# A change to a kernel

A Trainium2 kernel in Tile for eight cores. Each change is traced through the code before it is run; then its result is given, and at the end why.

## The inputs

From the reference program:

~~~python
D_MODEL = 1024
BATCH = 1
SEQ = 1024
DEPTH = 2
GRID_W = 64
Q_BLOCK = 128
HEAD_DIM = 64
EPS = 1e-6
ROPE_THETA = 10000.0
A_HEADS = 8
A_KV_HEADS = 2
A_GROUPS = A_HEADS // A_KV_HEADS
A_Q = A_HEADS * HEAD_DIM
A_KV = A_KV_HEADS * HEAD_DIM
A_OUT = A_Q
B_HEADS = 8
B_NOPE = 64
B_ROPE = 32
B_V = 64
B_Q_LORA = 256
B_KV_LORA = 128
B_OUT = B_HEADS * B_V
C_HEADS = 16
C_KV_HEADS = 4
C_GROUPS = C_HEADS // C_KV_HEADS
C_Q = C_HEADS * HEAD_DIM
C_KV = C_KV_HEADS * HEAD_DIM
WINDOW = 128
EVEN_IN = A_Q + 2 * A_KV + A_OUT + B_Q_LORA + B_KV_LORA + B_ROPE + B_OUT
EVEN_MIX = A_OUT + B_OUT
ODD_IN = C_Q + 2 * C_KV + C_Q
ODD_MIX = C_Q
N_EVEN = (DEPTH + 1) // 2
N_ODD = DEPTH // 2
kernel_name = "hybrid_gqa_mla_swa_adaln_encoder"
_drawn_inputs = setup_float32
def setup_float32(seed: int = 0) -> dict:
    key = jax.random.key(0)
    ks = jax.random.split(key, 20)
    f32 = jnp.float32
    nrm = lambda k, shape, s: jax.random.normal(k, shape, f32) * s
    gain = lambda k, shape: 1.0 + 0.02 * jax.random.normal(k, shape, f32)
    return {
        "x": nrm(ks[0], (BATCH, SEQ, D_MODEL), 1.0),
        "c": nrm(ks[1], (BATCH, D_MODEL), 1.0),
        "norm_w": gain(ks[2], (DEPTH, D_MODEL)),
        "ada_w": nrm(ks[3], (DEPTH, D_MODEL, 3 * D_MODEL), 0.02),
        "ada_b": nrm(ks[4], (DEPTH, 3 * D_MODEL), 0.02),
        "even_w_in": nrm(ks[5], (N_EVEN, D_MODEL, EVEN_IN), D_MODEL ** -0.5),
        "a_q_norm": gain(ks[6], (N_EVEN, HEAD_DIM)),
        "a_k_norm": gain(ks[7], (N_EVEN, HEAD_DIM)),
        "b_q_lora_norm": gain(ks[8], (N_EVEN, B_Q_LORA)),
        "b_kv_lora_norm": gain(ks[9], (N_EVEN, B_KV_LORA)),
        "b_w_uq": nrm(ks[10], (N_EVEN, B_Q_LORA, B_HEADS * (B_NOPE + B_ROPE)), B_Q_LORA ** -0.5),
        "b_w_uk": nrm(ks[11], (N_EVEN, B_KV_LORA, B_HEADS, B_NOPE), B_KV_LORA ** -0.5),
        "b_w_uv": nrm(ks[12], (N_EVEN, B_KV_LORA, B_HEADS, B_V), B_KV_LORA ** -0.5),
        "even_w_out": nrm(ks[13], (N_EVEN, EVEN_MIX, D_MODEL), EVEN_MIX ** -0.5),
        "odd_w_in": nrm(ks[14], (N_ODD, D_MODEL, ODD_IN), D_MODEL ** -0.5),
        "c_sink": nrm(ks[15], (N_ODD, C_HEADS), 0.5),
        "odd_w_out": nrm(ks[16], (N_ODD, ODD_MIX, D_MODEL), ODD_MIX ** -0.5),
        "final_norm": gain(ks[17], (D_MODEL,)),
    }
def setup_float32(seed=0):
    import zlib
    import numpy as np
    out = dict(_drawn_inputs(seed))
    spreads = {}
    factors = {'norm_w': 8.0,
     'ada_b': 4.305,
     'a_q_norm': 8.0,
     'a_k_norm': 8.0,
     'b_q_lora_norm': 8.0,
     'b_kv_lora_norm': 8.0,
     'b_w_uq': 3.52,
     'b_w_uk': 3.677,
     'c_sink': 8.0,
     'final_norm': 2.876}
    for name, (base, spread) in spreads.items():
        noise = np.random.default_rng([zlib.crc32(name.encode()), seed]).standard_normal(out[name].shape)
        drawn = base * np.exp(spread * noise) if base else spread * noise
        out[name] = __import__('jax').numpy.asarray(drawn.astype(out[name].dtype))
    for name, factor in factors.items():
        out[name] = (out[name] * factor).astype(out[name].dtype)
    return out
def setup_inputs():
    return {k: jnp.asarray(v).astype(jnp.bfloat16) for k, v in setup_float32(0).items()}
~~~

## The kernel

This version passes the check below. Parts that the changes do not touch are left out, as marked.

~~~python
from contextlib import ExitStack
import numpy as np
import concourse.bass as bass
from concourse import mybir
from concourse.kernels.custom_comms.operand import get_peer_info
from concourse.libnrt import PhysicalAddress, logical_to_physical_core_id
from concourse.masks import make_identity
BF = mybir.dt.bfloat16
F16 = mybir.dt.float16
F32 = mybir.dt.float32
F32R = mybir.dt.float32r
AF = mybir.ActivationFunctionType
AX = mybir.AxisListType
ALU = mybir.AluOpType
GRP = [list(range(8))]
EPS = 1e-6
NEG = -1.0e30
ALL = ("core_a", "core_b", "hbm")
def input_shard_spec():
    return {"x": (None, ALL, None), "ada_w": (None, None, ALL)}
def _tables():
    tok = np.arange(1024)
    row, col = tok // 64, tok % 64
    def cs(pos, dim):
        inv = (10000.0 ** (-np.arange(0, dim, 2, dtype=np.float32) / dim)).astype(np.float32)
        ang = pos.astype(np.float32)[:, None] * inv[None, :]
        return np.cos(ang).astype(np.float32), np.sin(ang).astype(np.float32)
    cr, sr = cs(row, 32)
    cc, sc = cs(col, 32)
# ... lines 30 to 41 left out
    dg = np.eye(128, dtype=np.float32)[:, None, :] * slopes[None, :, None]
    return rope, d, dg
def kernel(tc, ins, outs):
    nc = tc.nc
    out = outs[0]
    rope_np, d_np, dg_np = _tables()
    rope_t = nc.inline_tensor(rope_np, name="rope_tab")
    d_t = nc.inline_tensor(d_np.astype(mybir.dt.np(BF)), name="dist_tab")
    dg_t = nc.inline_tensor(dg_np.astype(mybir.dt.np(F16)), name="slope_tab")
    pid = nc.sync.partition_id()
    with ExitStack() as es:
        pool = es.enter_context(tc.tile_pool(name="sb", bufs=1))
        ps = es.enter_context(tc.tile_pool(name="ps", bufs=2, space=bass.MemoryType.PSUM))
        def T(shape, dt, name, bufs=1, tag=None):
            return pool.tile(shape, dt, name=name, bufs=bufs, tag=tag or name)
        def half():
            return ps.tile([128, 512], F32, name="half", tag="half", bufs=4)
        def ptb():
            return ps.tile([128, 1024], BF, name="ptb", tag="pt", bufs=2)
        def sm():
            return ps.tile([128, 512], F32, name="sm", tag="sm", bufs=2)
        def core(arm, rank):
            p = logical_to_physical_core_id(arm.logical - arm.logical % 8 + rank, arm.node_id_4)
            return PhysicalAddress.from_phys(p, node_id=arm.node_id_4)
        def send(cc, arm, rank, dst, src, sem):
            to = get_peer_info(arm.pa, core(arm, rank))
            cc.remote_dma(dst, src, remote_sem=sem, pid=to.peer_pid, routing_id=to.peer_routing_id,
                          dma_engine_mask=to.peer_dma_mask)
        def arrivals(arm, ranks):
            return sum(get_peer_info(core(arm, r), arm.pa).peer_dma_mask.bit_count() for r in ranks)
        def ring_exchange(win, snd):
            with tc.collective(replica_groups=GRP, shared_outs=[win[:]], sems=2, stream="ring") as cc:
                for arm in tc.SwitchCoreId([mybir.EngineType.Pool]):
                    me = arm.logical % 8
                    right, left = (me + 1) % 8, (me - 1) % 8
                    send(cc, arm, right, win[:, 0], snd[:], cc.sems[0])
                    send(cc, arm, left, win[:, 2], snd[:], cc.sems[1])
                    cc.wait_inc(cc.sems[0], arrivals(arm, [left]), acquire=[win[:]])
                    cc.wait_inc(cc.sems[1], arrivals(arm, [right]), acquire=[win[:]])
        def collect_on_0(ogt, og, yo):
            with tc.collective(replica_groups=GRP, shared_outs=[ogt[:]], sems=7, stream="out") as cc:
                for arm in tc.SwitchCoreId([mybir.EngineType.Pool]):
                    me = arm.logical % 8
                    if me:
                        for n in range(2):
                            cs_ = slice(n * 512, (n + 1) * 512)
                            send(cc, arm, 0, og[me - 1][:, cs_], yo[n][:], cc.sems[me - 1])
                    else:
                        cc.wait_entry_barrier(synchronizes=[ogt[:]])
                        for r in range(1, 8):
                            cc.wait_inc(cc.sems[r - 1], 2 * arrivals(arm, [r]), acquire=[og[r - 1]])
        def after(dmas, trig):
            dep = mybir.DependencyInfo(mybir.DependencyClass.Sync, mybir.DependencyReason.DATA)
            for d in dmas:
                tc.add_manual_dep(d.ins, trig.ins.name, dep, reason="hold bulk loads behind the exchange")
# ... lines 97 to 115 left out
        def w0load(a, b):
            return nc.sync.dma_start(out=w0[:, :, a:b], in_=w0s[:, :, a:b])
        w0load(512, 768)
        rope = T([128, 192], F32, "rope")
# ... lines 120 to 123 left out
        def load_q_side():
            w = [w0load(1280, 1696), w0load(0, 256), w0load(256, 512)]
            w.append(nc.sync.dma_start(out=wuqs[:], in_=ins["b_w_uq"][0].rearrange("(k p) (h d) -> p k h d", p=128, d=96)))
            w.append(nc.sync.dma_start(out=wuk[:], in_=ins["b_w_uk"][0].rearrange("c h d -> c (h d)")))
            return w
        wuk = T([128, 512], BF, "wuk")
        wuqs = T([128, 2, 8, 96], BF, "wuqs")
        wuq = T([128, 2, 512], BF, "wuq")
        wuv = T([128, 8, 64], BF, "wuv")
        wo0 = T([128, 8, 1024], BF, "wo0", tag="wo0")
        wo1 = T([128, 8, 1024], BF, "wo1")
        dist = T([128, 384], BF, "dist")
        def load_mid():
            w = [w0load(768, 1280), w0load(1696, 2208)]
            ada.append(T([128, 8, 384], BF, "ada1", tag="ada"))
            w.append(nc.sync.dma_start(out=ada[1][:], in_=ins["ada_w"][1].rearrange("(k p) f -> p k f", p=128)))
            w.append(nc.sync.dma_start(out=wuv[:], in_=ins["b_w_uv"][0]))
            v = ins["even_w_out"][0].rearrange("(k p) f -> p k f", p=128)
            for k in range(0, 8, 4):
                w.append(nc.sync.dma_start(out=wo0[:, k:k + 4], in_=v[:, k:k + 4]))
            return w
        def load_late():
            w = []
            w.append(nc.sync.dma_start(out=wo1[:], in_=ins["odd_w_out"][0].rearrange("(k p) f -> p k f", p=128)))
            w.append(nc.sync.dma_start(out=dist[:], in_=d_t[bass.ds(pid, 1)].rearrange("a p f -> (a p) f")))
            w.append(nc.sync.dma_start(out=sink[:], in_=ins["c_sink"][0].partition_broadcast(128)))
            w.append(nc.sync.dma_start(out=fnb[:], in_=ins["final_norm"][:].partition_broadcast(128)))
            return w
        ENG = mybir.EngineType
        ordered = ExitStack()
        ordered.enter_context(tc.manual_schedule(engines={ENG.PE, ENG.DVE, ENG.Activation, ENG.Pool}))
        idb = T([128, 128], BF, "idb")
        make_identity(nc, idb[:])
        nhalf = T([128, 8], F32, "nhalf")
        nc.gpsimd.memset(nhalf[:], -0.5)
        one32 = T([128, 128], F32, "one32")
        nc.gpsimd.memset(one32[:], 1.0)
        krp = T([128, 128], BF, "krp")
        nc.gpsimd.memset(krp[:], 0.0)
        idf = T([128, 128], F32, "idf")
        idh = T([128, 128], F16, "idh")
        ones = T([128, 2], F32R, "ones")
        def rstd(dst, ss, n):
            w = ss.shape[-1]
            t = T([128, w], F32, f"rs{n}_{w}", bufs=2)
            nc.vector.tensor_scalar(out=t[:], in0=ss, scalar1=1.0 / n, scalar2=EPS, op0=ALU.mult, op1=ALU.add)
            nc.gpsimd.tensor_tensor(out=dst, in0=t[:], in1=nhalf[:, :w], op=ALU.pow)
# ... lines 171 to 208 left out
        def ada_finish(l):
            nc.vector.tensor_tensor(out=mod[l][:], in0=modg[l][:].rearrange("p r t -> p (r t)"),
                                    in1=abT[:, 24 * l:24 * l + 24], op=ALU.add)
            nc.vector.scalar_tensor_tensor(out=sc[l][:], in0=mod[l][:, 8:16], scalar=1.0, in1=nwT[:, 8 * l:8 * l + 8],
                                           op0=ALU.add, op1=ALU.mult)
# ... lines 214 to 240 left out
        for p in range(4):
# ... lines 242 to 249 left out
            if p % 2 == 0:
                nc.vector.tensor_copy(hh[:, ks2], h32[:, ks2])
                nc.gpsimd.tensor_tensor(out=hl[:, ks2], in0=h32[:, ks2], in1=hh[:, ks2], op=ALU.subtract)
            else:
                nc.scalar.copy(hh[:, ks2], h32[:, ks2])
        for p in (1, 3):
            ks2 = slice(2 * p, 2 * p + 2)
            nc.vector.tensor_tensor(out=hl[:, ks2], in0=h32[:, ks2], in1=hh[:, ks2], op=ALU.subtract)
        def proj(dst, a, b, two):
            ks_ = [(k, h) for k in (0, 1, 4, 5, 2, 3, 6, 7) for h in ((hh, hl) if two else (hh,))]
            for i, (k, h) in enumerate(ks_):
                nc.tensor.matmul(dst, h[:, k], w0[:, k, a:b], start=i == 0, stop=i == len(ks_) - 1)
        sA = T([128, 640], BF, "sA")
        sB = T([128, 512], BF, "sB")
        gA = T([128, 8, 640], BF, "gA")
        gB = T([128, 8, 512], BF, "gB")
        pk, pva, pkv = half(), sm(), half()
        proj(pk[:, 0:128], 512, 640, True)
        proj(pva[:, 0:128], 640, 768, False)
        proj(pkv[:, 0:160], 1536, 1696, True)
        class Axial:
            def __init__(self, src, nh, c, s, name, bufs=1):
                self.src, self.nh, self.c, self.s = src, nh, c, s
                self.dst = T([128, nh, 64], F32, name + "f", bufs=bufs)
                self.t2 = T([128, nh, 64], F32, name + "t2", bufs=bufs)
            def products(self):
                nh = self.nh
                cb = self.c[:].rearrange("p (a f) -> p a f", a=1).broadcast_to([128, nh, 64])
                nc.vector.tensor_tensor(out=self.dst[:], in0=self.src.rearrange("p (h f) -> p h f", f=64), in1=cb, op=ALU.mult)
                s5 = self.src.rearrange("p (h r s e) -> p h r s e", r=2, s=2, e=16)
                t5 = self.t2[:].rearrange("p h (r s e) -> p h r s e", r=2, s=2)
                sb5 = self.s[:].rearrange("p (a r s e) -> p a r s e", a=1, r=2, s=2).broadcast_to([128, nh, 2, 2, 16])
                for j in range(2):
                    nc.vector.tensor_tensor(out=t5[:, :, :, j], in0=s5[:, :, :, 1 - j], in1=sb5[:, :, :, j], op=ALU.mult)
            def add(self):
                nc.vector.tensor_tensor(out=self.dst[:], in0=self.dst[:], in1=self.t2[:], op=ALU.add)
            def scale(self, r):
                rb = r.rearrange("p (h a) -> p h a", a=1).broadcast_to([128, self.nh, 64])
                nc.vector.tensor_tensor(out=self.dst[:], in0=self.dst[:], in1=rb, op=ALU.mult)
        def rope32(dst, src, nh, name):
            t2 = T([128, nh, 32], F32, name + "t2")
            ctb = rope[:, 128:160].rearrange("p (a f) -> p a f", a=1).broadcast_to([128, nh, 32])
            stb = rope[:, 160:192].rearrange("p (a f) -> p a f", a=1).broadcast_to([128, nh, 32])
            nc.vector.tensor_tensor(out=dst[:], in0=src, in1=ctb, op=ALU.mult)
            for j in range(2):
                nc.vector.tensor_tensor(out=t2[:, :, j * 16:(j + 1) * 16], in0=src[:, :, (1 - j) * 16:(2 - j) * 16],
                                        in1=stb[:, :, j * 16:(j + 1) * 16], op=ALU.mult)
            nc.vector.tensor_tensor(out=dst[:], in0=dst[:], in1=t2[:], op=ALU.add)
# ... lines 298 to 311 left out
        nc.scalar.activation(sA[:, 512:640].bitcast(F16), pva[:, 0:128], AF.Copy, scale=0.5)
        nc.scalar.copy(kp[:, 0:2, 64:128], kf[:])
        nc.scalar.copy(kp[:, 2:4, 64:128], kp[:, 2:4, 0:64])
        jk = T([128, 128], F32, "jk")
        sskv = T([128, 1], F32, "sskv")
        nc.scalar.activation(jk[:], pkv[:, 0:128], AF.Square, accum_out=sskv[:])
        pkT = ptb()
        for j in range(4):
            nc.tensor.transpose(pkT[:, j * 128:(j + 1) * 128], kp[:, j], idb[:])
        rkv = T([128, 1], F32, "rkv")
        rstd(rkv[:], sskv[:], 128)
        kr = T([128, 1, 32], F32, "kr")
        rope32(kr, pkv[:, 128:160].rearrange("p (a f) -> p a f", a=1), 1, "kr")
        nc.scalar.copy(sA[:, 256:512], pkT[:, 256:512])
        nc.vector.tensor_copy(sA[:, 0:256], pkT[:, 0:256])
        nc.vector.tensor_copy(krp[:, 0:32], kr[:, 0])
        nc.vector.tensor_tensor(out=krp[:, 64:96], in0=kr[:, 0], in1=krp[:, 0:32], op=ALU.subtract)
        nc.scalar.copy(krp[:, 32:64], kr[:, 0])
        kvn = T([128, 128], F32, "kvn")
        nc.vector.scalar_tensor_tensor(out=kvn[:], in0=pkv[:, 0:128], scalar=rkv[:], in1=gkv[:], op0=ALU.mult, op1=ALU.mult)
        qc, qs = gain_tabs(gq, "gq_", 0.125)
        pq = [None, None]
        pq[0] = half()
        proj(pq[0][:, 0:256], 0, 256, True)
        pkvT = sm()
        nc.tensor.transpose(pkvT[:, 0:128], kvn[:], idf[:])
        pkrT = ptb()
        nc.tensor.transpose(pkrT[:, 0:128], krp[:], idb[:])
        nc.scalar.copy(sB[:, 384:512].bitcast(F16), kvn[:])
        nc.scalar.copy(sB[:, 0:128], pkvT[:, 0:128])
        nc.vector.tensor_copy(sB[:, 256:384], pkrT[:, 0:128])
        nc.vector.tensor_tensor(out=sB[:, 128:256], in0=pkvT[:, 0:128], in1=sB[:, 0:128], op=ALU.subtract)
        with tc.collective(replica_groups=GRP, shared_outs=[gA[:], gB[:]], sems=2, stream="kv") as cc:
            incA = cc.remote_dma_broadcast_einops(gA[:], sA[:], remote_sem=cc.sems[0], repeat="R p f -> S p R f")
            incB = cc.remote_dma_broadcast_einops(gB[:], sB[:], remote_sem=cc.sems[1], repeat="R p f -> S p R f")
            trig_kv = cc.last_trigger
            cc.wait_inc(cc.sems[0], incA, acquire=[gA[:]])
            cc.wait_inc(cc.sems[1], incB, acquire=[gB[:]])
        after(load_mid(), trig_kv)
        gbc = {}
        def gate_row(l, tag, eng):
            gd = nc.dram_tensor(f"gate_row{l}", [8, 128], F32)
            pgr = sm()
            nc.tensor.transpose(pgr[0:8, 0:128], mod[l][:, 16:24], idf[:])
            grow = T([8, 128], F32, f"grow{l}")
            nc.vector.tensor_copy(grow[:], pgr[0:8, 0:128])
            eng.dma_start(out=gd[:, :], in_=grow[:])
            gbc[l] = T([128, 1024], F32, f"gbc{l}", tag=tag)
            return eng.dma_start(out=gbc[l][:], in_=gd[:, :].flatten().partition_broadcast(128))
        qT = T([128, 8, 128], BF, "qT")
        qps = {}
        def q_chain(g):
            src = pq[g][:, 0:256]
            sqq = T([128, 4, 64], F32, "sqq", bufs=2, tag="silu_t")
            nc.scalar.activation(sqq[:], src.rearrange("p (h f) -> p h f", f=64), AF.Square)
            ax = Axial(src, 4, qc, qs, "q", bufs=2)
            ssq = T([128, 4], F32, "ssq", bufs=2)
            rq = T([128, 4], F32, "rq", bufs=2)
            nc.vector.tensor_reduce(out=ssq[:], in_=sqq[:], op=ALU.add, axis=AX.X)
            rstd(rq[:], ssq[:], 64)
            ax.products()
            ax.add()
            ax.scale(rq[:])
            qp = qps[g] = T([128, 4, 2, 64], BF, "qp", bufs=2)
            nc.scalar.copy(qp[:, :, 0], ax.dst[:])
            nc.vector.tensor_tensor(out=qp[:, :, 1], in0=ax.dst[:], in1=qp[:, :, 0], op=ALU.subtract)
        def q_T(g):
            pqT = ptb()
            for h in range(4):
                nc.tensor.transpose(pqT[:, h * 128:(h + 1) * 128], qps[g][:, h].rearrange("p a f -> p (a f)"), idb[:])
            nc.scalar.copy(qT[:, 4 * g:4 * g + 4], pqT[:, 0:512].rearrange("p (h t) -> p h t", h=4))
        q_chain(0)
        pcq = half()
        proj(pcq[:, 0:256], 1280, 1536, True)
        gate_row(0, "fa", nc.sync)
        nc.gpsimd.tensor_copy(wuq[:].rearrange("p k (h d) -> p k h d", d=64), wuqs[:, :, :, 0:64])
        qrp = T([128, 8, 128], BF, "qrp")
        nc.gpsimd.memset(qrp[:, :, 96:128], 0.0)
        q_T(0)
        pq[1] = sm()
        proj(pq[1][:, 0:256], 256, 512, True)
        cqh = T([128, 2, 128], BF, "cqh")
        cql = T([128, 2, 128], BF, "cql")
        wukT = T([128, 4, 128], BF, "wukT")
        qnh = T([128, 4, 128], BF, "qnh")
        qnl = T([128, 4, 128], BF, "qnl")
        qlh = T([128, 8, 128], BF, "qlh")
        qll = T([128, 8, 128], BF, "qll")
        qrT = T([128, 8, 128], BF, "qrT")
        cqn = T([128, 256], F32, "cqn")
        def cq_norm():
            jq = T([128, 256], F32, "jq")
            sscq = T([128, 1], F32, "sscq")
            nc.scalar.activation(jq[:], pcq[:, 0:256], AF.Square, accum_out=sscq[:])
            rcq = T([128, 1], F32, "rcq")
            rstd(rcq[:], sscq[:], 256)
            nc.vector.tensor_scalar(out=cqn[:], in0=pcq[:, 0:256], scalar1=rcq[:], scalar2=96.0 ** -0.5,
                                    op0=ALU.mult, op1=ALU.mult)
        def cq_T():
            pcT = sm()
            for k in range(2):
                nc.tensor.transpose(pcT[:, k * 128:(k + 1) * 128], cqn[:, k * 128:(k + 1) * 128], idf[:])
            for k in range(2):
                nc.scalar.activation(cqh[:, k], pcT[:, k * 128:(k + 1) * 128], AF.Copy, scale=glT[:, k:k + 1])
                nc.vector.scalar_tensor_tensor(out=cql[:, k], in0=pcT[:, k * 128:(k + 1) * 128], scalar=glT[:, k:k + 1],
                                               in1=cqh[:, k], op0=ALU.mult, op1=ALU.subtract)
        def uk_T():
            pwk = ptb()
            for j in range(4):
                nc.tensor.transpose(pwk[:, j * 128:(j + 1) * 128], wuk[:, j * 128:(j + 1) * 128], idb[:])
            nc.scalar.copy(wukT[:], pwk[:, 0:512].rearrange("p (j c) -> p j c", j=4))
        cqs = [(k, cx) for k in range(2) for cx in (cqh, cql)]
        def q_nope():
            pqn = sm()
            for j in range(4):
                for i, (k, cx) in enumerate(cqs):
                    nc.tensor.matmul(pqn[:, j * 128:(j + 1) * 128], wuq[:, k, j * 128:(j + 1) * 128], cx[:, k],
                                     start=i == 0, stop=i == 3)
            pqn3 = pqn[:].rearrange("p (j t) -> p j t", j=4)
            nc.scalar.copy(qnh[:], pqn3)
            nc.vector.tensor_tensor(out=qnl[:], in0=pqn3, in1=qnh[:], op=ALU.subtract)
        def q_rope():
            pqr = sm()
            for i, (k, cx) in enumerate(cqs):
                nc.tensor.matmul(pqr[:, 0:256], cx[:, k], wuqs[:, k, :, 64:96], start=i == 0, stop=i == 3)
            qr = T([128, 8, 32], F32, "qr")
            rope32(qr, pqr[:, 0:256].rearrange("p (h f) -> p h f", f=32), 8, "qr")
            nc.vector.tensor_copy(qrp[:, :, 0:32], qr[:])
            nc.gpsimd.tensor_copy(qrp[:, :, 64:96], qr[:])
            nc.vector.tensor_tensor(out=qrp[:, :, 32:64], in0=qr[:], in1=qrp[:, :, 0:32], op=ALU.subtract)
        def slot(h):
            return (h % 2) * 4 + h // 2
        def q_lat(e):
            pql = sm()
            r = slice(64 * e, 64 * e + 64)
            for j in range(4):
                for x, qn in enumerate((qnh, qnl)):
                    nc.tensor.matmul(pql[:, j * 128:(j + 1) * 128], wukT[r, j], qn[r, j], start=x == 0, stop=x == 1)
            pql3 = pql[:].rearrange("p (h t) -> p h t", h=4)
            nc.scalar.copy(qlh[:, 4 * e:4 * e + 4], pql3)
            nc.vector.tensor_tensor(out=qll[:, 4 * e:4 * e + 4], in0=pql3, in1=qlh[:, 4 * e:4 * e + 4], op=ALU.subtract)
        def qr_T():
            pqrT = ptb()
            for h in range(8):
                nc.tensor.transpose(pqrT[:, h * 128:(h + 1) * 128], qrp[:, h], idb[:])
            pq3 = pqrT[:].rearrange("p (h t) -> p h t", h=8)
            nc.scalar.copy(qrT[:, 0:4], pq3[:, 0:4])
            nc.vector.tensor_copy(qrT[:, 4:8], pq3[:, 4:8])
        def silu2(dst, src, name):
            t = T([128, 512], F32, "silu_t", bufs=2)
            nc.scalar.activation(t[:], src, AF.Tanh, scale=0.5)
            nc.vector.scalar_tensor_tensor(out=dst, in0=t[:], scalar=1.0, in1=src, op0=ALU.add, op1=ALU.mult)
        gate0 = T([128, 2, 512], F16, "gate0")
        def gate_proj(j):
            a = (768, 1696)[j]
            pg = sm()
            proj(pg[:], a, a + 512, False)
            silu2(gate0[:, j], pg[:], f"g{j}")
        def load_w1(row1):
            w1 = T([128, 8, 2560], BF, "w1", tag="w")
            w1s = ins["odd_w_in"][0].rearrange("(k p) f -> p k f", p=128)
            for a, b in ((1024, 1536), (0, 1024), (1536, 2560)):
                after([nc.sync.dma_start(out=w1[:, :, a:b], in_=w1s[:, :, a:b])], row1)
            return w1
        raw = T([128, 1024], F16, "raw")
        mix = T([128, 1024], F16, "mix")
# ... lines 478 to 485 left out
        def scores(i):
            pS = [half(), half()]
            P = Ps[i] = T([128, 1024], BF, "P", bufs=3)
            h = i % 8
            for n in range(2):
                o = pS[n][:]
                ks_ = slice(4 * n, 4 * n + 4)
                if i < 8:
                    g = h // 4
                    terms = [(qT[:, h], gA[:, ks_, (2 * x + g) * 128:(2 * x + g + 1) * 128]) for x in range(2)]
                else:
                    terms = [(qlh[:, slot(h)], gB[:, ks_, 0:128]), (qlh[:, slot(h)], gB[:, ks_, 128:256]),
                             (qll[:, slot(h)], gB[:, ks_, 0:128]), (qrT[:, h], gB[:, ks_, 256:384])]
                for t, (l_, r_) in enumerate(terms):
                    nc.tensor.matmul(o, l_, r_, start=t == 0, stop=t == len(terms) - 1)
                nc.vector.tensor_reduce(out=nm2[:, i, n:n + 1], in_=o, op=ALU.max, axis=AX.X, negate=True)
            nc.vector.tensor_tensor(out=nmx[:, i:i + 1], in0=nm2[:, i, 0:1], in1=nm2[:, i, 1:2], op=ALU.min)
            for n in range(2):
                cs_ = slice(n * 512, (n + 1) * 512)
                nc.scalar.activation(P[:, cs_], pS[n][:], AF.Exp, bias=nmx[:, i:i + 1], accum_out=sums[:, i, n:n + 1])
        def probs_T(i):
            pT = ptb()
            P = Ps.pop(i)
            PT = PTs[i] = T([128, 8, 128], BF, "PT", bufs=3)
            for k in range(8):
                nc.tensor.transpose(pT[:, k * 128:(k + 1) * 128], P[:, k * 128:(k + 1) * 128], idb[:])
            nc.vector.tensor_copy(PT[:, 0:4], pT[:, 0:512].rearrange("p (k t) -> p k t", k=4))
            nc.scalar.copy(PT[:, 4:8], pT[:, 512:1024].rearrange("p (k t) -> p k t", k=4))
        def values(i):
            PT = PTs.pop(i)
            h = i % 8
            nc.vector.tensor_tensor(out=den[:, i:i + 1], in0=sums[:, i, 0:1], in1=sums[:, i, 1:2], op=ALU.add)
            nc.vector.reciprocal(out=rec[:, i:i + 1], in_=den[:, i:i + 1])
            pO = pOs[i] = sm()
            if i < 8:
                g = h // 4
                for k in range(8):
                    nc.tensor.matmul(pO[:, 0:64], PT[:, k], gA[:, k, 512 + 64 * g:576 + 64 * g].bitcast(F16), start=k == 0, stop=k == 7)
                finish_head(i)
            else:
                for k in range(8):
                    nc.tensor.matmul(pO[:, 0:128], gB[:, k, 384:512].bitcast(F16), PT[:, k], start=k == 0, stop=k == 7)
                ol = T([128, 128], F16, "ol", bufs=2)
                nc.scalar.activation(ol[:], pO[:, 0:128], AF.Copy, scale=1.0 / 32)
                pOs[i] = (pO, ol)
        def finish_head(i):
            h = i % 8
            if i < 8:
                src = pOs.pop(i)[:, 0:64]
            else:
                pO, ol = pOs.pop(i)
                src = pO[:, 128:192]
                nc.tensor.matmul(src, ol[:], wuv[:, h], start=True, stop=True)
            nc.vector.tensor_scalar_mul(raw[:, i * 64:(i + 1) * 64], src, rec[:, i:i + 1])
        def gating(f):
            fs = slice(f * 128, (f + 1) * 128)
            eng = nc.vector if f == 7 else nc.gpsimd
            eng.tensor_tensor(out=mix[:, fs], in0=raw[:, fs], in1=gate0[:].rearrange("p a f -> p (a f)")[:, fs], op=ALU.mult)
        def ptb16():
            return ps.tile([128, 1024], F16, name="ptb16", tag="pt", bufs=2)
        def mix_chunk(m, mt, f, eng):
            pm = ptb16()
            nc.tensor.transpose(pm[:, 0:128], m[:, f * 128:(f + 1) * 128], idh[:])
            eng(mt[:, f], pm[:, 0:128])
        py = None
        wo0h, wo1h = wo0[:].bitcast(F16), wo1[:].bitcast(F16)
        def out0(f, n, last):
            for d in range(4 * n, 4 * n + 4):
                nc.tensor.matmul(py[n][:, d % 4 * 128:(d % 4 + 1) * 128], wo0h[:, f, d * 128:(d + 1) * 128], mT[:, f],
                                 start=False, stop=last, skip_group_check=True)
        def fold_pieces():
            for l, (w, wh) in enumerate(((wo0, wo0h), (wo1, wo1h))):
                for f in range(8):
                    for n in range(2):
                        cs_ = slice(n * 512, (n + 1) * 512)
                        nc.gpsimd.tensor_tensor(out=wh[:, f, cs_], in0=w[:, f, cs_], in1=gbc[l][:, cs_], op=ALU.mult)
                        yield
        folds = fold_pieces()
        def fold(n):
            for _ in range(n):
                next(folds, None)
        w1 = None
        dg = None
        def mod1_start():
            after(load_late(), ada_start(1))
        def mod1_finish():
            nonlocal w1, dg
            ada_finish(1)
            w1 = load_w1(gate_row(1, "fb", nc.sync))
            dg = T([128, 16, 128], F16, "dg", tag="hx")
            nc.sync.dma_start(out=dg[:], in_=dg_t[:, :, :])
        extras = {
            0: (lambda: q_chain(1), cq_norm),
            1: (lambda: q_T(1), cq_T, uk_T),
            2: (q_nope, q_rope),
            3: (lambda: q_lat(0), lambda: q_lat(1), qr_T),
            4: (lambda: gate_proj(0), lambda: nc.gpsimd.tensor_scalar_mul(wuv[:], wuv[:], 16.0)),
            6: (lambda: gate_proj(1), mod1_start),
            9: (mod1_finish,),
        }
        if True:
            done, queued, gated, chunks, chunks_ = set(), [], [], [], []
            N = len(order)
            scores(order[0])
            for t in range(N + 3):
                if t + 1 < N:
                    scores(order[t + 1])
                for piece in extras.get(t, ()):
                    piece()
                for f in chunks_:
                    mix_chunk(mix, mT, f, nc.scalar.copy)
                    queued.append(f)
                chunks_, chunks = chunks, []
                if t < N:
                    probs_T(order[t])
                if 0 <= t - 1 < N:
                    values(order[t - 1])
                    if order[t - 1] < 8:
                        done.add(order[t - 1])
                if 0 <= t - 2 < N and order[t - 2] >= 8:
                    finish_head(order[t - 2])
                    done.add(order[t - 2])
                if t == N:
                    py = [half(), half()]
                    for d in range(8):
                        nc.tensor.matmul(py[d // 4][:, d % 4 * 128:(d % 4 + 1) * 128], xb[:, d * 128:(d + 1) * 128], idb[:],
                                         start=d % 4 == 0, stop=False, skip_group_check=True)
                    early = list(queued)
                    for f in early:
                        for n in range(2):
                            out0(f, n, False)
                for f in range(8):
                    if t >= (6 if f < 4 else 8) and {2 * f, 2 * f + 1} <= done and f not in gated:
                        gating(f)
                        gated.append(f)
                        chunks.append(f)
                fold(0 if t < 7 else 2)
            for f in chunks_ + chunks:
                mix_chunk(mix, mT, f, nc.scalar.copy)
                queued.append(f)
            assert len(queued) == 8
            rest = queued[len(early):]
            x1T = T([128, 8, 128], F32, "x1T", tag="fa")
            sq1 = T([128, 8, 128], F32R, "sq1", tag="fc")
            u1 = T([128, 8, 128], F32, "u1", tag="fb")
            h1 = T([128, 8, 128], F16, "h1")
            pss = sm()
            for n in range(2):
                for f in rest:
                    out0(f, n, f == rest[-1])
                py4 = py[n][:].rearrange("p (k t) -> p k t", k=4)
                nc.scalar.activation(sq1[:, 4 * n:4 * n + 4], py4, AF.Square)
            for d in range(4):
                nc.vector.tensor_scalar_mul(u1[:, d], py[0][:, d * 128:(d + 1) * 128], sc[1][:, d:d + 1])
            for d in range(8):
                nc.tensor.matmul(pss[:, 0:2], sq1[:, d], ones[:, 0:2], start=d == 0, stop=d == 7)
            r1c = T([128, 1], F32, "r1c")
            rstd(r1c[:], pss[:, 0:1], 1024)
            for d in range(4, 8):
                nc.scalar.activation(u1[:, d], py[1][:, d % 4 * 128:(d % 4 + 1) * 128], AF.Copy, scale=sc[1][:, d:d + 1])
            dr1 = T([128, 128], F32, "dr1")
            nc.vector.tensor_scalar_mul(dr1[:], idf[:], r1c[:])
            nc.tensor.matmul(pss[:, 128:256], one32[:], dr1[:], start=True, stop=True)
            hn = T([128, 8, 128], F32, "hn", tag="fc")
            for n in range(4):
                ds_ = slice(2 * n, 2 * n + 2)
                r1b = pss[:, 128:256].rearrange("p (a t) -> p a t", a=1).broadcast_to([128, 2, 128])
                nc.vector.tensor_tensor(out=hn[:, ds_], in0=u1[:, ds_], in1=r1b, op=ALU.mult)
                nc.scalar.activation(h1[:, 2 * n], hn[:, 2 * n], AF.Identity, bias=mod[1][:, 2 * n:2 * n + 1])
                nc.vector.tensor_scalar_add(h1[:, 2 * n + 1], hn[:, 2 * n + 1], mod[1][:, 2 * n + 1:2 * n + 2])
            nc.scalar.copy(x1T[:, 0:4], py[0][:].rearrange("p (k t) -> p k t", k=4))
            nc.scalar.copy(x1T[:, 4:8], py[1][:].rearrange("p (k t) -> p k t", k=4))
        ordered.close()
        win = T([128, 3, 512], F16, "win")
        pk1 = sm()
        for j in range(2):
            for d in range(8):
                nc.tensor.matmul(pk1[:, j * 128:(j + 1) * 128], w1[:, d, 1024 + j * 128:1024 + (j + 1) * 128], h1[:, d],
                                 start=d == 0, stop=d == 7)
        for d in range(8):
            nc.tensor.matmul(pk1[:, 256:512], h1[:, d], w1[:, d, 1280:1536], start=d == 0, stop=d == 7)
        snd = T([128, 512], F16, "snd")
        nc.vector.tensor_copy(snd[:, 0:256], pk1[:, 0:256])
        nc.scalar.activation(snd[:, 256:512], pk1[:, 256:512], AF.Copy, scale=0.5)
        nc.gpsimd.tensor_copy(win[:, 1], snd[:])
        ring_exchange(win, snd)
        fold(32)
        q1 = T([128, 16, 128], F16, "q1", tag="ada")
        nc.gpsimd.memset(q1[:], 0.0)
        for j in range(8):
            pq1 = sm()
            for d in range(8):
                nc.tensor.matmul(pq1[:, 0:128], w1[:, d, j * 128:(j + 1) * 128], h1[:, d], start=d == 0, stop=d == 7)
            r = slice(64 * ((j // 2) % 2), 64 * ((j // 2) % 2) + 64)
            nc.scalar.activation(q1[r, 2 * j], pq1[0:64, 0:128], AF.Copy, scale=0.125)
            nc.vector.tensor_scalar_mul(q1[r, 2 * j + 1], pq1[64:128, 0:128], 0.125)
        gate1 = T([128, 2, 512], F16, "gate1")
        for j in range(2):
            pg = sm()
            for d in range(8):
                nc.tensor.matmul(pg[:], h1[:, d], w1[:, d, 1536 + j * 512:2048 + j * 512], start=d == 0, stop=d == 7)
            silu2(gate1[:, j], pg[:], f"gc{j}")
# ... lines 688 to 694 left out
        def scores1(j):
            pS = [half(), half()]
            P1 = P1s[j] = T([128, 2, 385], BF, "P1", bufs=3, tag="P")
            gg = j // 4
            for e in range(2):
                h = 2 * j + e
                o = pS[e][:, 0:384]
                nc.tensor.matmul(o, dg[:, h], dist[:], start=True, stop=False)
                nc.tensor.matmul(o, q1[:, h], win[:, :, gg * 128:(gg + 1) * 128], start=False, stop=True)
                nc.tensor.matmul(pS[e][:, 384:385], idb[:], sink[:, h:h + 1], start=True, stop=True,
                                 skip_group_check=True)
                nc.vector.tensor_reduce(out=nm1[:, h:h + 1], in_=pS[e][:, 0:385], op=ALU.max, axis=AX.X, negate=True)
            for e in range(2):
                h = 2 * j + e
                nc.scalar.activation(P1[:, e], pS[e][:, 0:385], AF.Exp, bias=nm1[:, h:h + 1], accum_out=sum1[:, h:h + 1])
        def probs1_T(j):
            pT = ptb()
            P1 = P1s.pop(j)
            for e in range(2):
                for b in range(3):
                    nc.tensor.transpose(pT[:, (3 * e + b) * 128:(3 * e + b + 1) * 128], P1[:, e, b * 128:(b + 1) * 128], idb[:])
            PT1 = PT1s[j] = T([128, 6, 128], BF, "PT1", bufs=3, tag="PT")
            nc.vector.tensor_copy(PT1[:, 0:4], pT[:, 0:512].rearrange("p (k t) -> p k t", k=4))
            nc.scalar.copy(PT1[:, 4:6], pT[:, 512:768].rearrange("p (k t) -> p k t", k=2))
        def values1(j):
            PT1 = PT1s.pop(j)
            hs = slice(2 * j, 2 * j + 2)
            nc.vector.reciprocal(out=rec1[:, hs], in_=sum1[:, hs])
            pO = sm()
            for e in range(2):
                g = j // 2
                for b in range(3):
                    nc.tensor.matmul(pO[:, e * 64:(e + 1) * 64], PT1[:, 3 * e + b], win[:, b, 256 + g * 64:320 + g * 64],
                                     start=b == 0, stop=b == 2)
            js = slice(j * 128, (j + 1) * 128)
            rb = rec1[:, hs].rearrange("p (e a) -> p e a", a=1).broadcast_to([128, 2, 64])
            nc.vector.tensor_tensor(out=raw1[:, js].rearrange("p (e f) -> p e f", e=2),
                                    in0=pO[:, 0:128].rearrange("p (e f) -> p e f", e=2), in1=rb, op=ALU.mult)
            eng = nc.vector if j == 7 else nc.gpsimd
            eng.tensor_tensor(out=mix1[:, js], in0=raw1[:, js], in1=gate1[:].rearrange("p a f -> p (a f)")[:, js], op=ALU.mult)
        ogt = T([128, 7, 1024], BF, "og", tag="wo0")
        og = [ogt[:, r] for r in range(7)]
        x2 = T([128, 1024], BF, "x2j", tag="junk")
        ss2 = T([128, 2], F32, "ss2")
        with tc.manual_schedule(engines={ENG.PE, ENG.DVE, ENG.Activation}):
            scores1(0)
            py1 = None
            for t in range(11):
                if t + 1 < 8:
                    scores1(t + 1)
                if t < 8:
                    probs1_T(t)
                if 3 <= t:
                    mix_chunk(mix1, mT1, t - 3, nc.scalar.copy)
                if 1 <= t < 9:
                    values1(t - 1)
                if t == 8:
                    py1 = [half(), half()]
                    for d in range(8):
                        nc.tensor.matmul(py1[d // 4][:, d % 4 * 128:(d % 4 + 1) * 128], x1T[:, d], idf[:], start=d % 4 == 0, stop=False,
                                         skip_group_check=True)
                    for f in range(5):
                        for n in range(2):
                            cs_ = slice(n * 512, (n + 1) * 512)
                            nc.tensor.matmul(py1[n][:], mT1[:, f], wo1h[:, f, cs_], start=False, stop=False, skip_group_check=True)
            for n in range(2):
                cs_ = slice(n * 512, (n + 1) * 512)
                for f in (5, 6, 7):
                    nc.tensor.matmul(py1[n][:], mT1[:, f], wo1h[:, f, cs_], start=False, stop=f == 7, skip_group_check=True)
                nc.scalar.activation(x2[:, cs_], py1[n][:], AF.Square, accum_out=ss2[:, n:n + 1])
            sst = T([128, 1], F32, "sst")
            nc.vector.tensor_tensor(out=sst[:], in0=ss2[:, 0:1], in1=ss2[:, 1:2], op=ALU.add)
# ... lines 767 to 780 left out
~~~

## The check

Each version is built for the chip and then run in the instruction-level simulator with its race detector on. The run must end, and the outputs must be finite and agree with the reference within bounds. A version can fail by a data race, a semaphore race, a deadlock, NaN or inf, wrong values, a read of memory that it has not written, or a refusal by the build. The simulator fills memory that was never written with NaN and refuses most reads of bytes that still belong to an earlier tile. Tile gives a tile its slot at its first write; tiles of one tag take their slots in the order in which the code first writes them, while other ready work may be reordered; a deadlock over slots is found when the kernel is built. The race detector takes semaphore waits and drains, with what follows from them, as order. Queue order serves between TensorE's matmuls and transposes, except in the row-tile case below; on another engine it does not order a compute instruction's write after an earlier compute instruction's read, whatever the distance. It also counts as data races, when nothing orders them, two engines on one PSUM bank and 32-partition quadrant, reads included; two matmuls from different row tiles of one tiling mode into one bank and quadrant; and two Pool instructions in which different Q7 cores both read or both write the same 16 partitions, the cores being counted from each operand's start partition. A wait on an engine's compute instruction covers its earlier compute instructions. Most reads of SBUF or PSUM bytes last written under another tensor's name are refused, padding included.

## Change 1, to the kernel above

~~~diff
--- before.py
+++ after.py
@@ -58,6 +58,8 @@
             return ps.tile([128, 512], F32, name="half", tag="half", bufs=4)
         def ptb():
             return ps.tile([128, 1024], BF, name="ptb", tag="pt", bufs=2)
+        def ptf():
+            return ps.tile([128, 512], F32, name="ptf", tag="pt", bufs=2)
         def sm():
             return ps.tile([128, 512], F32, name="sm", tag="sm", bufs=2)
         def core(arm, rank):
@@ -351,7 +353,7 @@
         gbc = {}
         def gate_row(l, tag, eng):
             gd = nc.dram_tensor(f"gate_row{l}", [8, 128], F32)
-            pgr = sm()
+            pgr = ptf()
             nc.tensor.transpose(pgr[0:8, 0:128], mod[l][:, 16:24], idf[:])
             grow = T([8, 128], F32, f"grow{l}")
             nc.vector.tensor_copy(grow[:], pgr[0:8, 0:128])
@@ -360,16 +362,20 @@
             return eng.dma_start(out=gbc[l][:], in_=gd[:, :].flatten().partition_broadcast(128))
         qT = T([128, 8, 128], BF, "qT")
         qps = {}
-        def q_chain(g):
+        axs = {}
+        def q_chain_a(g):
             src = pq[g][:, 0:256]
             sqq = T([128, 4, 64], F32, "sqq", bufs=2, tag="silu_t")
             nc.scalar.activation(sqq[:], src.rearrange("p (h f) -> p h f", f=64), AF.Square)
             ax = Axial(src, 4, qc, qs, "q", bufs=2)
             ssq = T([128, 4], F32, "ssq", bufs=2)
             rq = T([128, 4], F32, "rq", bufs=2)
+            axs[g] = (ax, rq)
             nc.vector.tensor_reduce(out=ssq[:], in_=sqq[:], op=ALU.add, axis=AX.X)
             rstd(rq[:], ssq[:], 64)
             ax.products()
+        def q_chain_b(g):
+            ax, rq = axs[g]
             ax.add()
             ax.scale(rq[:])
             qp = qps[g] = T([128, 4, 2, 64], BF, "qp", bufs=2)
@@ -380,19 +386,26 @@
             for h in range(4):
                 nc.tensor.transpose(pqT[:, h * 128:(h + 1) * 128], qps[g][:, h].rearrange("p a f -> p (a f)"), idb[:])
             nc.scalar.copy(qT[:, 4 * g:4 * g + 4], pqT[:, 0:512].rearrange("p (h t) -> p h t", h=4))
-        q_chain(0)
-        pcq = half()
+        wukT = T([128, 4, 128], BF, "wukT")
+        def uk_T():
+            pwk = ptb()
+            for j in range(4):
+                nc.tensor.transpose(pwk[:, j * 128:(j + 1) * 128], wuk[:, j * 128:(j + 1) * 128], idb[:])
+            nc.scalar.copy(wukT[:], pwk[:, 0:512].rearrange("p (j c) -> p j c", j=4))
+        q_chain_a(0)
+        pcq = sm()
         proj(pcq[:, 0:256], 1280, 1536, True)
+        q_chain_b(0)
+        pq[1] = sm()
+        proj(pq[1][:, 0:256], 256, 512, True)
+        q_T(0)
+        uk_T()
         gate_row(0, "fa", nc.sync)
         nc.gpsimd.tensor_copy(wuq[:].rearrange("p k (h d) -> p k h d", d=64), wuqs[:, :, :, 0:64])
         qrp = T([128, 8, 128], BF, "qrp")
         nc.gpsimd.memset(qrp[:, :, 96:128], 0.0)
-        q_T(0)
-        pq[1] = sm()
-        proj(pq[1][:, 0:256], 256, 512, True)
         cqh = T([128, 2, 128], BF, "cqh")
         cql = T([128, 2, 128], BF, "cql")
-        wukT = T([128, 4, 128], BF, "wukT")
         qnh = T([128, 4, 128], BF, "qnh")
         qnl = T([128, 4, 128], BF, "qnl")
         qlh = T([128, 8, 128], BF, "qlh")
@@ -408,18 +421,13 @@
             nc.vector.tensor_scalar(out=cqn[:], in0=pcq[:, 0:256], scalar1=rcq[:], scalar2=96.0 ** -0.5,
                                     op0=ALU.mult, op1=ALU.mult)
         def cq_T():
-            pcT = sm()
+            pcT = ptf()
             for k in range(2):
                 nc.tensor.transpose(pcT[:, k * 128:(k + 1) * 128], cqn[:, k * 128:(k + 1) * 128], idf[:])
             for k in range(2):
                 nc.scalar.activation(cqh[:, k], pcT[:, k * 128:(k + 1) * 128], AF.Copy, scale=glT[:, k:k + 1])
                 nc.vector.scalar_tensor_tensor(out=cql[:, k], in0=pcT[:, k * 128:(k + 1) * 128], scalar=glT[:, k:k + 1],
                                                in1=cqh[:, k], op0=ALU.mult, op1=ALU.subtract)
-        def uk_T():
-            pwk = ptb()
-            for j in range(4):
-                nc.tensor.transpose(pwk[:, j * 128:(j + 1) * 128], wuk[:, j * 128:(j + 1) * 128], idb[:])
-            nc.scalar.copy(wukT[:], pwk[:, 0:512].rearrange("p (j c) -> p j c", j=4))
         cqs = [(k, cx) for k in range(2) for cx in (cqh, cql)]
         def q_nope():
             pqn = sm()
@@ -575,23 +583,27 @@
             dg = T([128, 16, 128], F16, "dg", tag="hx")
             nc.sync.dma_start(out=dg[:], in_=dg_t[:, :, :])
         extras = {
-            0: (lambda: q_chain(1), cq_norm),
-            1: (lambda: q_T(1), cq_T, uk_T),
-            2: (q_nope, q_rope),
-            3: (lambda: q_lat(0), lambda: q_lat(1), qr_T),
-            4: (lambda: gate_proj(0), lambda: nc.gpsimd.tensor_scalar_mul(wuv[:], wuv[:], 16.0)),
-            6: (lambda: gate_proj(1), mod1_start),
+            0: (lambda: q_T(1), q_nope),
+            1: (q_rope,),
+            2: (lambda: q_lat(0),),
+            3: (lambda: q_lat(1),),
+            4: (qr_T,),
+            6: (lambda: gate_proj(0), lambda: nc.gpsimd.tensor_scalar_mul(wuv[:], wuv[:], 16.0)),
+            7: (mod1_start,),
+            8: (lambda: gate_proj(1),),
             9: (mod1_finish,),
         }
         if True:
             done, queued, gated, chunks, chunks_ = set(), [], [], [], []
             N = len(order)
+            q_chain_a(1)
+            cq_norm()
             scores(order[0])
+            q_chain_b(1)
+            cq_T()
             for t in range(N + 3):
                 if t + 1 < N:
                     scores(order[t + 1])
-                for piece in extras.get(t, ()):
-                    piece()
                 for f in chunks_:
                     mix_chunk(mix, mT, f, nc.scalar.copy)
                     queued.append(f)
@@ -605,6 +617,8 @@
                 if 0 <= t - 2 < N and order[t - 2] >= 8:
                     finish_head(order[t - 2])
                     done.add(order[t - 2])
+                for piece in extras.get(t, ()):
+                    piece()
                 if t == N:
                     py = [half(), half()]
                     for d in range(8):
@@ -615,11 +629,12 @@
                         for n in range(2):
                             out0(f, n, False)
                 for f in range(8):
-                    if t >= (6 if f < 4 else 8) and {2 * f, 2 * f + 1} <= done and f not in gated:
+                    if t >= (7 if f < 4 else 9) and {2 * f, 2 * f + 1} <= done and f not in gated:
                         gating(f)
                         gated.append(f)
                         chunks.append(f)
-                fold(0 if t < 7 else 2)
+                if 7 <= t < 15:
+                    fold(2)
             for f in chunks_ + chunks:
                 mix_chunk(mix, mT, f, nc.scalar.copy)
                 queued.append(f)
@@ -627,7 +642,7 @@
             rest = queued[len(early):]
             x1T = T([128, 8, 128], F32, "x1T", tag="fa")
             sq1 = T([128, 8, 128], F32R, "sq1", tag="fc")
-            u1 = T([128, 8, 128], F32, "u1", tag="fb")
+            u1 = T([128, 8, 128], F32, "u1", tag="gA")
             h1 = T([128, 8, 128], F16, "h1")
             pss = sm()
             for n in range(2):
@@ -669,7 +684,7 @@
         nc.scalar.activation(snd[:, 256:512], pk1[:, 256:512], AF.Copy, scale=0.5)
         nc.gpsimd.tensor_copy(win[:, 1], snd[:])
         ring_exchange(win, snd)
-        fold(32)
+        fold(10)
         q1 = T([128, 16, 128], F16, "q1", tag="ada")
         nc.gpsimd.memset(q1[:], 0.0)
         for j in range(8):
@@ -736,7 +751,7 @@
         og = [ogt[:, r] for r in range(7)]
         x2 = T([128, 1024], BF, "x2j", tag="junk")
         ss2 = T([128, 2], F32, "ss2")
-        with tc.manual_schedule(engines={ENG.PE, ENG.DVE, ENG.Activation}):
+        with tc.manual_schedule(engines={ENG.PE, ENG.DVE, ENG.Activation, ENG.Pool}):
             scores1(0)
             py1 = None
             for t in range(11):
@@ -748,6 +763,7 @@
                     mix_chunk(mix1, mT1, t - 3, nc.scalar.copy)
                 if 1 <= t < 9:
                     values1(t - 1)
+                fold(1)
                 if t == 8:
                     py1 = [half(), half()]
                     for d in range(8):
~~~

### Trace

1. The diff, in order.
 - New `ptf()`: an F32 [128,512] PSUM tile on tag "pt", two slots.
 - `gate_row`: `pgr` goes from tag "sm" to "pt".
 - `q_chain` is split into `_a` (square, reduce, rstd, products) and `_b` (add, scale, qp), joined by `axs`.
 - `wukT` and `uk_T` move up and are called before the loop. `pcq` goes from "half" to "sm". `pq[1]` is projected before `q_T(0)`.
 - `cq_T`: `pcT` goes from "sm" to "pt".
 - `extras` are rescheduled, and now run after `finish_head` instead of after `scores`. `q_chain_a(1)`, `cq_norm`, `q_chain_b(1)` and `cq_T` precede the loop.
 - Gating thresholds go from 6/8 to 7/9. Folds run two per trip for t = 7..14.
 - `u1`: tag "fb" becomes "gA". `fold(32)` becomes `fold(10)`.
 - The second manual schedule takes in Pool, with `fold(1)` per trip.

2. PSUM shape and legality. `ptf` is 512 × 4 = 2048 bytes, and `ptb` is 1024 × 2 = 2048, so tag "pt" stays at two banks. `pgr` takes an fp32 transpose with `idf` into an F32 tile and reads only `[0:8, 0:128]`, which that transpose wrote. `pcT` writes and reads columns 0..255. Names and bytes match. The Trainium skill's page on PSUM has a transpose write its input dtype, which is F32 here.

3. "sm" slots before the loop. `pva` is read into `sA` and `pkvT` into `sB`, so both are finished before `pcq` and `pq[1]` are needed. These two then fill both slots. Does anything ask for "sm" before they are freed? `gate_row(0)` and `cq_T` now use "pt"; `scores` uses "half". `q_chain_a(1)` is the last reader of `pq[1]`, and `cq_norm` of `pcq`; both come before `scores(order[0])`. The next "sm" user is `pqn` in trip 0. No cycle.

4. "half" slots: `pk`, `pkv`, `pq[0]`, then two per head. `pq[0]` is last read in `q_chain_a(0)`. Dropping `pcq` from this tag only loosens it.

5. Early `uk_T`: is `wuk` loaded by then? `load_q_side` issues `w0load(1280, 1696)`, which `proj(pkv[:, 0:160], 1536, 1696, True)` already reads, so the call stands above this point and the same function loads `wuk`. `wukT` is allocated before the def is called. Closed.

6. The split chain. `axs[g] = (ax, rq)` is stored before `_b` uses it. The tiles "qf", "qt2" and `rq` have bufs=2 for g = 0, 1. `ax.scale` on DVE waits for `pow` on Pool, whose input was issued earlier on DVE. `cq_norm` likewise waits for its own rstd. Pool's earlier `wuq` copy waits only for a load, so no loop forms.

7. Query order in the trips.
 - t=0: `scores(order[1])`, probs, `q_T(1)`, `q_nope` (cqh, cql from `cq_T`).
 - t=1: `scores(order[2])`, then `q_rope` writes `qrp`.
 - t=2 and t=3: `q_lat(0)`, `q_lat(1)`.
 - t=4: `scores(order[5])`, and only afterwards `qr_T`.
 Thus heads 4..7 may stand from index 2 on, and B heads from index 6 on. The old code allowed B from index 5 (`qr_T` at t=3, scores at t=4). `order` is in the left-out lines, so a B head at index 5 can be neither shown nor excluded. Under a plain 0..15 order the first B head is index 8, scored at t=7, after everything.

8. `wuv` scaling by 16 now sits at t=6, after `finish_head(order[4])`. A B head at index 6 or later finishes at t=8 or later, after the scaling. Closed under the same condition.

9. Gates. `gate_proj(0)` at t=6 writes `gate0[:, 0]`, and A gating begins at t=7. `gate_proj(1)` at t=8 writes the other half, and B gating begins at t=9 at the earliest. Written before read in both. The last read of `w0` and `hh` is t=8; `load_w1` (tag "w") and `dg` (tag "hx") come at t=9. Good.

10. Does an extra on "sm" get trapped behind a held `pO`? A B head holds its `pO` until `finish_head` one trip later, with the next `values` issued first on PE. Extras now run after `finish_head`, so at most one `pO` is held, and `pg` or `pql` takes the other slot and is read out at once. With slots from the free pool, the next `values` takes the slot the extra left. `gate_row(1)` at t=9 has left the tag altogether. What `ada_start(1)` takes at t=7 is left out.

11. Folds. t = 7..14 gives 8 × 2 = 16 pieces, which is all of l=0 (8 f × 2 n). `out0` first reads `wo0h` at t=16, and `x1T` takes tag "fa" from `gbc[0]` after the loop: complete. `gbc[1]` is made at t=9, before the first l=1 piece. Then 10 pieces, then one per trip: 6 remain, done at t = 0..5. `wo1h` is first read at t == 8. Old total was 24 + 8, new is 16 + 10 + 6 = 32. Closed.

12. `u1` in "gA": 8·128·4 = 4096 bytes inside gA's 10240, bufs=1. Could a peer still write there? `cc.wait_inc(cc.sems[0], incA, acquire=[gA[:]])` covers every arrival before the first score. The last readers are A `scores` and `values` on PE, all issued before `u1`; the slot release waits for them. Tag "fb" now stays with `gbc[1]` through the late folds, so `u1` no longer waits on pieces that come later in the code. A left-out tile on "fb" cannot be ruled out.

13. Pool in the second manual schedule. Its work per trip is the gating multiply, waiting on DVE's `raw1`, and one fold, waiting on `gbc[1]` and `wo1`. At t=8 no fold remains, so PE waits for nothing later on Pool. All fold operands start at partition 0, so the Q7 cores keep their own partitions. Whether the tail's collective stands inside the block is not printed.

14. Weighing. No printed line gives a certain fault. The riskiest new accesses are `scores` reading `qrT` after the later `qr_T`, which depends on the unseen `order`, and `u1` over `gA`, closed by the `wait_inc` and by PE's earlier reads. The counts for folds, gates and slots agree, so a pass is the forecast, with doubt left for the unseen order and tail.

Verdict before the run: it passes the check (chance of passing: 73 in 100).

### Result

The version passed the check.

## Why change 1 passed

A near version deadlocked:

~~~text
concourse.bass_interp.DeadlockException: Deadlock detected!
Tile u1_1407 (needed by I-1428, InstTensorScalarPtr from kernel.py::654) is waiting for a slot of tag 'fb' of pool 'sb' (bufs=1); all of that tag's slots are held by gbc1_1051.
If the tiles on a line above must be live at the same time, raise bufs= for their tag or give some of them another tag.
Core 0, ins I-1429, InstTensorScalarPtr from kernel.py::654 deadlocked waiting for instruction I-1428, InstTensorScalarPtr from kernel.py::654 to start in instruction I-1429
[cut]
~~~

From that version to this one:

~~~diff
--- before.py
+++ after.py
@@ -643,5 +643,5 @@
             x1T = T([128, 8, 128], F32, "x1T", tag="fa")
             sq1 = T([128, 8, 128], F32R, "sq1", tag="fc")
-            u1 = T([128, 8, 128], F32, "u1", tag="fb")
+            u1 = T([128, 8, 128], F32, "u1", tag="gA")
             h1 = T([128, 8, 128], F16, "h1")
             pss = sm()
~~~

The likeliest place to break is the slot of `u1`. The folds that read `gbc[1]`, allocated by `gate_row(1, "fb", nc.sync)`, now end late. The loop runs 16 pieces, all for layer 0, so all 16 layer-1 pieces follow `u1` in the code: `fold(10)`, then one per trip at t = 0..5.

The second manual schedule now holds Pool in code order. From t = 1 each `fold(1)` stands behind the multiply into `mix1` in `values1`, which needs `h1`, and `h1` is computed from `u1`.

With `u1` on tag "fb" (bufs=1) this closes a cycle: `u1` needs the slot of `gbc1`, and the last folds holding that slot wait for work that needs `u1`. The near version's message names exactly this wait: `u1_1407`, slots "held by gbc1_1051". The Pool leg is read from the code.

The differing line, `tag="gA"`, removes it. `gA` has 10240 bytes per partition against 4096 for `u1`. Its readers in `scores` and `values` precede `u1`, and its arrivals are covered by `cc.wait_inc(cc.sems[0], incA, acquire=[gA[:]])`.

The earlier kernel kept `u1` on "fb" with 24 pieces in the loop and 8 left for `fold(32)`. That call stands after `ordered.close()`, and the second manual schedule did not list Pool, so those 8 pieces were under no manual order and could likely run ahead.

On a chip. No chip run of this version is shown, and a pass in the simulator leaves that open.

The trace in hindsight. The forecast was right. Step 12 decided it: `u1` in "gA" no longer waits on "pieces that come later in the code". Step 11 gives the counts, which recount correctly: 16 + 10 + 6 = 32 now, 24 + 8 before. Step 13 has the Pool order, but the trace did not join the three into the cycle that "fb" would have formed.



Steps 7 and 8 rested on the left-out `order`, step 10 left `ada_start(1)` open, and step 12 left open another tile on "fb". The pass means none of these breaks the check in the run version; which order the heads take is still not printed.

To carry over. When work that reads a single-slot tile is moved later and its engine is put in a manual schedule, check whether the next tile of that tag is needed by anything ahead of that work on the engine.
